# A change to a kernel

A Trainium2 kernel in raw Bass. Each change is traced through the code before it is run; then its result is given, and at the end why.

## The inputs

From the reference program:

~~~python
D_MODEL = 1024
BATCH = 1
SEQ = 128
DEPTH = 2
DEC_BATCH = 1
DEC_SEQ = 256
PAST_LEN = 128
GRID_W = 64
Q_BLOCK = 128
ROPE_BASE = 10000.0
NORM_EPS = 1e-6
DIFF_HEADS = 4
DIFF_QK_DIM = 32
DIFF_V_DIM = 2 * DIFF_QK_DIM
MLA_HEADS = 4
MLA_Q_RANK = 256
MLA_KV_RANK = 128
MLA_NOPE_DIM = 64
MLA_ROPE_DIM = 32
MLA_V_DIM = 64
GQA_HEADS = 8
GQA_KV_HEADS = 2
GQA_HEAD_DIM = 64
GQA_GROUP = GQA_HEADS // GQA_KV_HEADS
MIX_WIDTH = DIFF_HEADS * DIFF_V_DIM + MLA_HEADS * MLA_V_DIM + GQA_HEADS * GQA_HEAD_DIM
IN_SIZES = (DIFF_HEADS * 2 * DIFF_QK_DIM, DIFF_HEADS * 2 * DIFF_QK_DIM, DIFF_HEADS * DIFF_V_DIM,
            MLA_Q_RANK, MLA_KV_RANK, MLA_ROPE_DIM,
            GQA_HEADS * GQA_HEAD_DIM, GQA_KV_HEADS * GQA_HEAD_DIM, GQA_KV_HEADS * GQA_HEAD_DIM)
PEER_HEADS = 8
PEER_N_KEYS = 128
PEER_N_EXPERTS = PEER_N_KEYS * PEER_N_KEYS
PEER_KEY_DIM = 256
PEER_TOPK = 16
PEER_BLOCK = 128
kernel_name = "hybrid_diffusion_peer_trunk_step"
~~~

The reference program's inputs, by name, type and shape:

~~~text
x_prompt: float32 [1, 128, 1024]
x_sample: float32 [1, 256, 1024]
c: float32 [1, 1024]
cache_diff_k: float32 [1, 2, 128, 4, 2, 32]
cache_diff_v: float32 [1, 2, 128, 4, 64]
cache_mla_ckv: float32 [1, 2, 128, 128]
cache_mla_krope: float32 [1, 2, 128, 32]
cache_gqa_k: float32 [1, 2, 128, 2, 64]
cache_gqa_v: float32 [1, 2, 128, 2, 64]
c_ctx: float32 [1024]
w_mod: float32 [2, 1024, 6144]
b_mod: float32 [2, 6144]
w_in: float32 [2, 1024, 1952]
diff_lambda: float32 [2, 4, 32]
diff_subln_g: float32 [2, 64]
mla_q_norm_g: float32 [2, 256]
mla_kv_norm_g: float32 [2, 128]
mla_w_uq: float32 [2, 256, 384]
mla_w_ukv: float32 [2, 128, 512]
gqa_q_norm_g: float32 [2, 64]
gqa_k_norm_g: float32 [2, 64]
w_out: float32 [2, 1024, 1024]
ln1_g: float32 [2, 1024]
ln1_b: float32 [2, 1024]
ln2_g: float32 [2, 1024]
ln2_b: float32 [2, 1024]
peer_wq: float32 [2, 1024, 2048]
peer_keys: float32 [2, 8, 2, 128, 128]
peer_u: float32 [2, 16384, 1024]
peer_v: float32 [2, 16384, 1024]
~~~

## The kernel

This version passes the check below. Parts that the changes do not touch are left out, as marked.

~~~python
import math
from contextlib import ExitStack
import concourse.bass as bass
from concourse import mybir
F32 = mybir.dt.float32
I32 = mybir.dt.int32
U32 = mybir.dt.uint32
ALU = mybir.AluOpType
ACT = mybir.ActivationFunctionType
X = mybir.AxisListType.X
P = 128
D = 1024
KT = D // P
# ... lines 14 to 16 left out
EPS = 1e-6
ALPHA = (2 * L) ** 0.25
N_EXP = 128 * 128
TOPK = 16
R_HEADS = 8
SLOTS = R_HEADS * TOPK
AQ, AK, AV, CQ, CKV, KR, GQ, GK, GV, WIN = 0, 256, 512, 768, 1024, 1152, 1184, 1696, 1824, 1952
CA_K, CA_V, CA_CKV, CA_KR, CA_GK, CA_GV, CA_N = 0, 256, 512, 640, 672, 800, 928
G_Q, G_K, G_SUB, G_KV, G_CQ, G_N = 0, 64, 128, 192, 320, 576
WT = 2048 + 256
IN_T = 8
IN_C = WIN // IN_T
OUT_T = 4
WQ_T = 8
MOD_T = 4
UQ_N = 384
# ... lines 33 to 39 stand in the diff
GELU_C = (2 / math.pi) ** 0.5
RROWS = 2
BLOCKS = {"P": (0,), "S": (1, 2)}
KEYS = {"P": 1, "S": 3}
KV = 3840
# ... lines 45 to 62 stand in the diff
def block_steps(l, s, b):
    out = [("q_t", l, s, b, 0), ("q_rope", l, s, b, 0), ("qm_t", l, s, b, 0)]
    out += [("heads", l, s, b, i) for i in range(MATS + HEAD_TURNS)]
    out += [("mix", l, s, b, 0), ("h_t", l, s, b, 1)]
    out += [("wout", l, s, b, n) for n in range(OUT_T)]
    out += [("ln_x", l, s, b, i) for i in range(3)] + [("ln_h", l, s, b, i) for i in range(2)] + [("h_t", l, s, b, 2)]
    for n in range(WQ_T + 1):
        out += [("route", l, s, b, n)]
        if n >= 2:
            out += [("topk", l, s, b, n - 2)]
        if n - 2 == R_HEADS // 2 - 1:
            out += [("pick", l, s, b, i) for i in (0, 1)]
    return out + [("topk", l, s, b, R_HEADS - 1)] + [("pick", l, s, b, i) for i in (2, 3)] + [("idx_t", l, s, b, 0)]
def mod_steps(l, rows_=range(6)):
    return [("mod", l, "", row, c) for row in rows_ for c in range(MOD_T)]
def fill(steps, fillers, after):
    out, todo, due = [], list(fillers), 0
    for x in steps:
        out.append(x)
        due += after.get(x[0], 0)
        out += todo[:int(due)]
        todo, due = todo[int(due):], due % 1
# ... lines 85 to 91 stand in the diff
        while u < n:
            at = min(n, u // HALF * HALF + HALF)
            out.append(("u", l, "", b, (u, at - u)))
            u = at
            if u % HALF == 0:
# ... lines 97 to 106 stand in the diff
        while v < n:
            at = min(n, v // HALF * HALF + HALF)
            if v % HALF == 0:
                out.append(("wdiag", l, "", b, v // HALF))
            out.append(("v", l, "", b, (v, at - v)))
# ... lines 112 to 146 stand in the diff
    return steps
def rows_wanted(x):
    kind, l, s, b, e = x
    st = {"P": 0, "S": 1}.get(s, int(b > 0))
    if kind == "ln1" and b == 2:
        return ()
    return tuple(16 * l + (2 * r + st if r < 6 else 6 + r) for r in
# ... lines 154 to 169 stand in the diff
        return (e < WQ_T) + (e > 0), 0
    return {"idx_t": (0, 1), "gelu": (0, e), "cond": (0, 1), "mod": (1, 0), "row": (2, 0), "h_t": (0, 2), "win": (1, 0), "k_t": (0, 2), "q_t": (1, 2), "qm_t": (0, 1),
            "cache_t": (0, 2), "kv_mla": (4 + KEYS.get(s, 0), 0), "wout": (1, 0)}.get(kind, (0, 0))
def walk():
    mm = t = slot = 0
    for x in STEPS:
        yield x, mm, t, slot
        a, b = banks_used(x)
        mm, t = mm + a, t + b
# ... lines 179 to 183 left out
def load_plan():
    at = list(enumerate(STEPS))
    tiles = []
    for i, (kind, l, s, b, e) in at:
        if kind == "mod":
            tiles.append([("mod", l, MOD_T * b + e), i, i])
        if kind == "win":
            tiles.append([("win", l, b), i, i])
# ... lines 192 to 196 left out
            tiles.append([("wout", l, e), i, i])
# ... lines 198 to 202 left out
    for n, (what, first, last) in enumerate(tiles):
# ... lines 204 to 210 left out
def trunk_program(nc, t_in, t_out):
    with ExitStack() as ctx:
        def sb(name, shape, dt=F32):
            return ctx.enter_context(nc.sbuf_tensor(name, shape, dt))
        def ps(name, shape):
            return ctx.enter_context(nc.psum_tensor(name, shape, F32))
        def sem(name):
            return ctx.enter_context(nc.semaphore(name))
        expert = sb("expert", [P, RING, D])
        wt = sb("wt", [P, WRING, WT])
# ... lines 221 to 227 stand in the diff
        area = sb("area", [P, AREA])
        cache = sb("cache", [P, CA_N])
        ident = sb("ident", [P, P])
        iota = sb("iota", [P, TOPK])
        rope = sb("rope", [P, 2, 192])
# ... lines 233 to 239 stand in the diff
        mods = sb("mods", [P, D])
        sel = sb("sel", [P, 32])
        plus = sb("plus", [P, 8])
        i16 = sb("i16", [P, 16, TOPK], U32)
        bi = sb("bi", [P, R_HEADS, TOPK], U32)
        bit = sb("bit", [P, SLOTS], U32)
# ... lines 246 to 253 left out
        acc = ps("acc", [P, D])
        mmb = [ps(f"mmb{i}", [P, 512]) for i in range(2)]
        trb = [ps(f"trb{i}", [P, 512]) for i in range(2)]
        ob = [ps(f"ob{i}", [P, 512]) for i in range(2)]
        def cut(t, at, shape):
# ... lines 259 to 265 left out
        def proj(b):
            j = max(b - 1, 0)
            return wide[:, j * WIN:(j + 1) * WIN]
        def part(l, b):
            return (3 * l + b) % 2
        def views(first, last, *shapes):
            out, at = [], first
# ... lines 273 to 278 left out
        qdT, qgT, qmT, qm, cqT, E, ET, od = views(KV, AREA, (2, P), (4, P), (4, P), (UQ_N,), (2, P), (2, 384), (2, 384),
# ... lines 280 to 286 left out
        cond_e = area[0:2 * KT, L * P + P:L * P + 2 * P]
        t1, t2 = tmp[:, 0:640], tmp[:, 640:1280]
        const_in = sem("const_in")
        cache_in = sem("cache_in")
        w_in_slot = [sem(f"w_in_slot{i}") for i in range(WRING)]
        cond_in = sem("cond_in")
# ... lines 293 to 299 stand in the diff
        t_free = sem("t_free")
        sc_full = sem("sc_full")
        nmax_ready = sem("nmax_ready")
        o_full = sem("o_full")
# ... lines 304 to 310 left out
        prep_done = sem("prep_done")
        roped = sem("roped")
        kv_stored = sem("kv_stored")
# ... lines 314 to 317 left out
        landed = [sem(f"landed{i}") for i in range(RING)]
# ... lines 319 to 337 left out
        loads, tile_uses = load_plan()
        mm_after = [mm + banks_used(x)[0] for x, mm, _, _ in walk()]
        block = ctx.enter_context(nc.Block())
        @block.sync
        def _(sp):
            for dst, src in ((ident[:], t_in["ident"]), (cond_rows, t_in["cond"])):
                sp.dma_start(dst, src).then_inc(cond_in, 16)
# ... lines 345 to 355 stand in the diff
                        sp.dma_start(mods[16 * ll + 12:16 * ll + 16, :], t_in["ln"][ll].rearrange("n c d -> (n c) d")
# ... lines 357 to 365 stand in the diff
                        sp.wait_ge(mm_free, mm_after[end])
                    sp.dma_start(cache[:], t_in["cache"][n]).then_inc(cache_in, 16)
            ys = 0
            for b, dst in ((0, t_out["y_prompt"]), (1, t_out["y_sample"][0:P, :]), (2, t_out["y_sample"][P:2 * P, :])):
                ys += 1
                sp.wait_ge(y_ready, ys)
                sp.dma_start(dst, x[:, b, :]).then_inc(y_stored, 16)
            sp.wait_ge(y_stored, 16 * ys)
# ... lines 374 to 381 stand in the diff
            for (kind, l, s, b, e), mm, t, slot in walk():
                if kind == "idx_t":
                    at_idx[l, b] = t
                if kind not in "uv":
                    continue
                k0, n = e
                for k in range(k0, k0 + n):
# ... lines 389 to 397 left out
                    if kind == "u":
                        at = eidx[:, part(l, b), k:k + 1]
                    else:
                        at = eidx_t[:, part(l, b), token(k):token(k) + 1]
                    pool.indirect_dma_start(expert[:, g % RING, :], None, table, bass.IndirectOffsetOnAxis(at, 0)
                                            ).then_inc(landed[g % RING], 16)
        @block.tensor
        def _(pe):
            n = counter()
            tile = 0
            def mm_bank(u):
                if u >= 2:
                    pe.wait_ge(mm_free, u - 1)
                return mmb[u % 2]
# ... lines 412 to 415 left out
            def weights():
                nonlocal tile
                pe.wait_ge(w_in_slot[tile % WRING], 16 * (tile // WRING + 1))
                tile += 1
                return wt[:, (tile - 1) % WRING, :]
            for (kind, l, s, b, e), mm, t, slot in walk():
                B = BLOCKS.get(s, ())
                NB, KB = len(B), KEYS.get(s, 0)
                K = KB * P
                j = max(b - 1, 0)
                cols = slice(j * P, (j + 1) * P)
                if kind == "cond":
                    pe.wait_ge(cond_in, 32)
# ... lines 429 to 445 stand in the diff
                        pe.matmul(mm_bank(mm + half)[:], sel[:, e:e + 1].to_broadcast([P, P]),
                                  mods[:, half * 512:half * 512 + 512], start=True, stop=True).then_inc(mm_full, 1)
                if kind == "h_t":
                    if e == 2:
                        pe.wait_ge(h2_ready, n("h2"))
                        src = h2[:]
                    else:
                        pe.wait_ge(tok_ready, n("tok"))
                        src = tok[:]
                    for half in range(2):
                        bank = t_bank(t + half)
                        for q in range(4):
                            c = 4 * half + q
# ... lines 459 to 471 stand in the diff
                    if e == 0:
                        pe.wait_ge(t_free, t)
# ... lines 474 to 484 stand in the diff
                        m = pe.transpose(bank[:, q * P:(q + 1) * P], p[:, c:c + P], ident[:])
                    m.then_inc(t_full, 1)
                    bank = t_bank(t + 1)
                    pe.transpose(bank[0:96, 0:P], p[:, KR - 64:GQ], ident[:]).then_inc(t_full, 1)
                if kind == "q_t":
                    p = proj(b)
# ... lines 491 to 504 left out
                    m.then_inc(mm_full, 1)
                if kind == "qm_t":
                    if s == "S":
                        pe.wait_ge(roped, n("roped"))
                    else:
                        pe.wait_ge(mm_free, mm)
# ... lines 511 to 522 left out
                if kind == "kv_mla":
                    pe.wait_ge(t_free, t)
                    ukv = weights()[:, 0:UKV_N].rearrange("p (h c) -> p h c", h=4)
                    for h in range(4):
                        bank = mm_bank(mm + h)
                        pe.matmul(bank[0:64, 0:K], ukv[:, h, 0:64], ckvT[:, 0:K], start=True, stop=True
                                  ).then_inc(mm_full, 1)
                    for kb in range(KB):
                        bank = mm_bank(mm + 4 + kb)
                        pe.matmul(bank[:, 0:256], ckvT[:, kb * P:(kb + 1) * P], ukv[:, :, 64:128], start=True, stop=True
                                  ).then_inc(mm_full, 1)
                if kind == "heads":
                    if e == 0:
                        pe.wait_ge(mm_free, mm)
# ... lines 537 to 551 left out
                    def turns(m, u):
                        bank = t_bank(u)
                        pe.wait_ge(mm_free, at_mm[m] + 1)
# ... lines 555 to 558 left out
                    def values(m, kb):
                        own = kb < NB
                        src = proj(B[kb]) if own else cache
# ... lines 562 to 587 left out
                if kind == "route":
                    if e == 0:
                        pe.wait_ge(t_free, t)
                        at_wq = {}
                    if e < WQ_T:
                        bank = mm_bank(mm)
                        w = weights()
# ... lines 595 to 601 stand in the diff
                        use, w = at_wq[e - 1]
                        bank = mm_bank(mm + (e < WQ_T))
                        pe.wait_ge(mm_free, use + 1)
                        for i in range(2):
                            m = pe.matmul(bank[:, i * P:(i + 1) * P], qT[:, (e - 1) % 2, i, :],
                                          w[:, 2048 + i * P:2048 + (i + 1) * P], start=True, stop=True)
                        m.then_inc(mm_full, 1)
# ... lines 609 to 614 left out
                if kind == "v":
                    k0, cnt = e
                    for k in range(k0, k0 + cnt, 4):
# ... lines 618 to 623 left out
                        for i in range(4):
                            pe.wait_ge(landed[(g + i) % RING], 16 * ((g + i) // RING + 1))
                        at = 16 * (1 - h) + 32 * c
# ... lines 627 to 635 left out
        def _(act):
            n = counter()
            def link(ins):
                ins.then_inc(a_seq, 1)
                act.wait_ge(a_seq, n("a_seq"))
            def mm_copy(dst, src_of, u):
                act.wait_ge(mm_full, n("mm_full"))
                act.activation(dst, src_of(mmb[u % 2]), ACT.Copy).then_inc(mm_free, 1)
# ... lines 644 to 647 left out
            act.activation(cond_e, cond_rows, ACT.Exp, scale=-1.0).then_inc(cond_exp, 1)
            for (kind, l, s, b, e), mm, t, slot in walk():
                B = BLOCKS.get(s, ())
                NB, KB = len(B), KEYS.get(s, 0)
                K = KB * P
                j = max(b - 1, 0)
# ... lines 654 to 666 stand in the diff
                        act.wait_ge(mm_free, mm)
                    act.sem_inc(mm_free, 1)
                if kind == "row":
                    k = n("rows") - 1
                    if k >= RROWS:
                        act.wait_ge(rows_used, k - RROWS + 1)
                    for half in range(2):
                        mm_copy(rows[:, k % RROWS, half * 512:half * 512 + 512], lambda bk: bk[:], mm + half)
# ... lines 675 to 695 stand in the diff
                    act.activation(kdT[:, :, cols], bank[:, 0:256].rearrange("p (a c) -> p a c", a=2), ACT.Copy)
                    act.activation(kgT[:, cols], bank[:, 256:384], ACT.Copy)
                    act.activation(ckvT[:, cols], bank[:, 384:512], ACT.Copy).then_inc(t_free, 1)
                    bank = t_wait(t + 1)
                    for h in range(4):
                        m = act.activation(kmT[64:96, h, cols], bank[64:96, 0:P], ACT.Copy)
# ... lines 702 to 713 left out
                if kind == "qm_t":
                    bank = t_wait(t)
                    act.activation(qmT[0:96], bank[0:96, :].rearrange("p (a c) -> p a c", a=4), ACT.Copy,
                                   scale=SCALE[8]).then_inc(t_free, 1)
# ... lines 718 to 732 left out
                if kind == "heads":
# ... lines 734 to 738 left out
                    at_mm[e] = mm
                    m = e - 1
                    if 0 <= m < MATS:
                        act.wait_ge(nmax_ready, n("nmax"))
                        act.activation(E[:, m % 2, 0:K], mmb[at_mm[m] % 2][:, 0:K], ACT.Exp, bias=neg_max[:, m:m + 1],
# ... lines 744 to 749 stand in the diff
                    if e < WQ_T:
                        mm_copy(qT[:, e % 2], lambda bk: bk[:, 0:256].rearrange("p (i c) -> p i c", i=2), mm)
                    if e > 0:
                        head = n("head") - 1
# ... lines 754 to 757 left out
                if kind == "pick" and e % 2 == 1:
                    act.wait_ge(gate_diff, n("gate"))
                    half = gate[:, part(l, b), e // 2 * SLOTS // 2:(e // 2 + 1) * SLOTS // 2]
                    act.activation(half, half, ACT.Exp).then_inc(gate_exp, 1)
                if kind == "u" and e[0] == 0:
# ... lines 763 to 768 stand in the diff
                if kind == "idx_t":
                    if 3 * l + b >= 2:
                        act.wait_ge(slot_done, SLOTS * (3 * l + b - 1))
# ... lines 772 to 786 left out
            act.wait_ge(kv_stored, n("kv_out", 0))
        @block.vector
        def _(v):
            n = counter()
            def link(ins):
                ins.then_inc(v_seq, 1)
# ... lines 793 to 800 stand in the diff
                    link(v.tensor_tensor(t, dst, dst, ALU.mult))
                    link(v.scalar_tensor_tensor(out=t, in0=t, scalar=-0.5, in1=val, op0=ALU.mult, op1=ALU.mult))
                    link(v.scalar_tensor_tensor(out=dst, in0=t, scalar=1.5, in1=dst, op0=ALU.add, op1=ALU.mult))
            def normed(dst, src):
                for c in range(2):
                    link(v.bn_stats(small[:, 16 + 6 * c:22 + 6 * c], src[:, c * 512:(c + 1) * 512]))
# ... lines 807 to 825 stand in the diff
                                         ALU.mult))
            def rotate(p3, groups, half, table):
                w = 2 * half
                cos, sin = table[:, 0:w], table[:, w:2 * w]
                a = t1[:, 0:groups * w].rearrange("p (g w) -> p g w", w=w)
                c = t2[:, 0:groups * w].rearrange("p (g w) -> p g w", w=w)
                link(v.tensor_tensor(a, p3, cos.unsqueeze(1).to_broadcast([P, groups, w]), ALU.mult))
                link(v.tensor_tensor(c[:, :, 0:half], p3[:, :, half:w],
                                     sin[:, 0:half].unsqueeze(1).to_broadcast([P, groups, half]), ALU.mult))
                link(v.tensor_tensor(c[:, :, half:w], p3[:, :, 0:half],
                                     sin[:, half:w].unsqueeze(1).to_broadcast([P, groups, half]), ALU.mult))
                link(v.tensor_tensor(p3, a, c, ALU.add))
            def row():
                k = n("row") - 1
                v.wait_ge(mm_free, at_row[k] + 2)
# ... lines 841 to 855 left out
            v.tensor_tensor(cond_rows, cond_rows, cond_e, ALU.mult).then_inc(cond_silu, 1)
            v.wait_ge(mods_in, 16 * 3 * L)
            link(v.tensor_scalar(mods[:], mods[:], plus[:, 4:5], None, ALU.add))
            def lambdas():
                v.wait_ge(const_in, 16 * N_CONST)
# ... lines 861 to 872 left out
            full = 0
            for (kind, l, s, b, e), mm, t, slot in walk():
                B = BLOCKS.get(s, ())
                NB, KB = len(B), KEYS.get(s, 0)
                K = KB * P
                p = proj(b) if kind == "prep" else None
                full += banks_used((kind, l, s, b, e))[0] if kind != "heads" else 0
# ... lines 880 to 895 stand in the diff
                        gain_row, shift_row = row(), row()
                    link(v.tensor_tensor(tok[:], tok[:], gain_row, ALU.mult))
                    v.tensor_tensor(tok[:], tok[:], shift_row, ALU.add).then_inc(tok_ready, 1)
                    v.wait_ge(tok_ready, n("tok"))
# ... lines 900 to 917 stand in the diff
                    v.wait_ge(mm_free, mm)
                    rotate(qm.rearrange("p (h d) -> p h d", d=96)[:, :, 64:96], 4, 16, rope[:, b - 1, 0:64])
                    v.sem_inc(roped, 1)
                if kind == "heads":
# ... lines 922 to 929 left out
                    for m0 in {11: (0,), 19: (8,), 22: (16,)}.get(e, ()):
# ... lines 931 to 933 left out
                        link(v.reciprocal(small[:, 46:46 + cnt], row_sum[:, m0:m0 + cnt]))
                        dst = od if m0 == 0 else tok[:, 64 * (m0 - 4):64 * (m0 - 4 + cnt)]
                        v.tensor_tensor(dst.rearrange("p (h d) -> p h d", d=64),
                                        ob[use % 2][:, 0:64 * cnt].rearrange("p (h d) -> p h d", d=64),
# ... lines 938 to 950 stand in the diff
                    y = tok[:]
                    if e == 0:
                        v.wait_ge(mm_free, mm)
                        link(v.tensor_tensor(y, y, row(), ALU.mult))
# ... lines 955 to 978 left out
                if kind == "topk":
                    v.wait_ge(mm_free, at_scores[e] + 1)
# ... lines 981 to 1039 left out
                if kind == "u":
# ... lines 1041 to 1043 left out
                    for k in range(k0, k0 + cnt):
                        g = slot + k - k0
                        r = g % RING
                        v.wait_ge(landed[r], 16 * (g // RING + 1))
                        v.tensor_tensor_reduce(expert[:, r, :], expert[:, r, :], acc[:], 1.0, 0.0,
                                               ALU.mult, ALU.add, dots[:, k:k + 1]).then_inc(dot_ready, 1)
                if kind == "gelu":
# ... lines 1051 to 1055 left out
                    v.tensor_tensor(poly, poly, xs, ALU.mult).then_inc(tanh_in, 1)
# ... lines 1057 to 1062 left out
                    v.tensor_tensor(acts[:, sl], th, gate[:, part(l, b), sl], ALU.mult).then_inc(act_ready, 1)
                if kind == "idx_t":
                    at_idx_t = t
                if kind == "fin":
                    z = tmp[:, 0:D]
                    if e == 0:
                        r = row()
                        v.wait_ge(slot_done, SLOTS * (3 * l + b + 1))
                        v.tensor_tensor(z, acc[:], r, ALU.mult).then_inc(acc_read, 1)
                        v.wait_ge(acc_read, n("acc"))
                        v.sem_inc(rows_used, 1)
                    if e == 1:
                        link(v.scalar_tensor_tensor(out=z, in0=x[:, b, :], scalar=ALPHA, in1=z,
                                                    op0=ALU.mult, op1=ALU.add))
                        normed(z, z)
                    if e == 2:
                        link(v.tensor_tensor(z, z, row(), ALU.mult))
                        link(v.tensor_tensor(x[:, b, :], z, row(), ALU.add))
# ... lines 1081 to 1087 stand in the diff
    import numpy as np
    layers, rows, cols = w.shape
    v = w.reshape(layers, rows // P, P, cols // width, width)
    return np.ascontiguousarray(v.transpose(0, 3, 2, 1, 4)).reshape(layers, cols // width, P, rows // P * width)
# ... lines 1092 to 1103 left out
def kernel(x_prompt, x_sample, c, cache_diff_k, cache_diff_v, cache_mla_ckv, cache_mla_krope,
# ... lines 1105 to 1118 left out
    arrays = {
        "ident": np.eye(P, dtype=np.float32),
        "iota": np.tile(np.arange(TOPK, dtype=np.float32), (P, 1)),
# ... lines 1122 to 1141 left out
    t_in = {k: nc.dram_tensor(f"in_{k}", v.shape, F32, kind="ExternalInput").ap() for k, v in arrays.items()}
    t_out = {k: nc.dram_tensor(f"out_{k}", shape, F32, kind="ExternalOutput").ap() for k, shape in _OUTS}
# ... lines 1144 to 1150 left out
~~~

## The check

Each version is built for the chip and then run in the instruction-level simulator with its race detector on. The run must end, and the outputs must be finite and agree with the reference within bounds. A version can fail by a data race, a semaphore race, a deadlock, NaN or inf, wrong values, a read of memory that it has not written, or a refusal by the build. The simulator fills memory that was never written with NaN and refuses most reads of bytes that still belong to an earlier tile.

## Change 1, to the kernel above

~~~diff
--- before.py
+++ after.py
@@ -33,7 +33,7 @@
 UKV_N = 512
 MATS = 20
 SCALE = [32 ** -0.5] * 8 + [96 ** -0.5] * 4 + [64 ** -0.5] * 8
-RING = 15
+RING = 14
 WRING = 3
 HALF = SLOTS // 2
 STRIP = 16 + 33 * 15 + 33
@@ -45,18 +45,30 @@
 AREA = KV + 3968
 def lambda_init(l):
     return 0.8 - 0.6 * math.exp(-0.3 * l)
-COST = {"mod": 4, "ln1": 3, "win": 7, "prep": 3, "k_t": 2, "q_t": 4, "q_rope": 1, "qm_t": 1, "cache_t": 2,
-        "kv_mla": 5, "heads": 2.5, "mix": 3, "h_t": 2, "wout": 4, "ln_x": 3, "ln_h": 3, "route": 6.5, "topk": 2,
-        "pick": 3, "fin": 3, "idx_t": 1, "row": 1}
+COST = {"mod": 2.8, "ln1": (5.5, 2.8), "h_t": 2.5, "win": 6.8, "prep": (1.2, 7, 2.6, 3), "k_t": 2, "q_t": 4, "q_rope": 1.5,
+        "qm_t": 1, "cache_t": 2, "kv_mla": 5, "heads": 2, "mix": 1, "wout": 3.6, "ln_x": (2.5, 5.2, 2.5),
+        "ln_h": (5.2, 2.5), "route": 1.5, "topk": 4.7, "pick": (4.4, 6.5, 4.4, 6.5), "fin": (1.3, 6.5, 2.5), "idx_t": 1}
+def cost_of(x):
+    c = COST[x[0]]
+    return c[x[4]] if type(c) is tuple else c
 PREP_PIECES = {"P": 2, "S": 4}
 HEAD_TURNS = 3
-def common_steps(l, s):
+WIN_ORDER = (3, 4, 5, 6, 7, 0, 1, 2)
+def ln1_steps(l, s, b):
+    return [("ln1", l, s, b, 0), ("ln1", l, s, b, 1), ("h_t", l, s, b, 0)]
+def win_steps(l, s):
     out = []
-    for b in BLOCKS[s]:
-        out += [("ln1", l, s, b, 0), ("ln1", l, s, b, 1), ("h_t", l, s, b, 0)]
-    out += [("win", l, s, n, 0) for n in range(IN_T)]
-    for b in BLOCKS[s]:
-        out += [("prep", l, s, b, i) for i in range(PREP_PIECES[s])] + [("k_t", l, s, b, 0)]
+    for n in WIN_ORDER:
+        out.append(("win", l, s, n, 0))
+        if n == 4:
+            out += [("prep", l, s, b, 0) for b in BLOCKS[s]]
+        if n == 7:
+            out += [("prep", l, s, b, i) for b in BLOCKS[s] for i in range(1, max(PREP_PIECES[s] - 1, 2))]
+    if s == "S":
+        out += [("prep", l, s, b, 3) for b in BLOCKS[s]]
+    return out
+def key_steps(l, s):
+    out = [("k_t", l, s, b, 0) for b in BLOCKS[s]]
     if s == "S":
         out += [("cache_t", l, s, 0, 0)]
     return out + [("kv_mla", l, s, 0, 0)]
@@ -85,7 +97,7 @@
     return out + todo
 def weave(l, b, during_u, during_v):
     out = []
-    cost, done = sum(COST[x[0]] for x in during_u), 0
+    cost, done = sum(cost_of(x) for x in during_u), 0
     u = 0
     def u_to(n):
         nonlocal u
@@ -97,10 +109,10 @@
                 out.append(("gelu", l, "", b, u // HALF - 1))
     for x in during_u:
         out.append(x)
-        done += COST[x[0]]
+        done += cost_of(x)
         u_to(int(SLOTS * done / cost))
     u_to(SLOTS)
-    cost, done = sum(COST[x[0]] for x in during_v), 0
+    cost, done = sum(cost_of(x) for x in during_v), 0
     v = 0
     def v_to(n):
         nonlocal v
@@ -112,35 +124,35 @@
             v = at
     for x in during_v:
         out.append(x)
-        done += COST[x[0]]
+        done += cost_of(x)
         v_to(int(HALF // 2 * done / cost) * 4)
     v_to(SLOTS)
     return out + [("fin", l, "", b, 0)]
 def fin_rest(l, b):
     return [("fin", l, "", b, i) for i in (1, 2)]
+def early_mod(x):
+    return x[0] == "mod" and x[1] == 0 and x[3] < 5
 def plan():
-    prompt = common_steps(0, "P") + block_steps(0, "P", 0)
-    steps = [("cond", 0, "", 0, 0)] + mod_steps(0, (0,)) + [prompt.pop(0)] + mod_steps(0, (1,))
+    p, s1, s2 = ln1_steps(0, "P", 0), ln1_steps(0, "S", 1), ln1_steps(0, "S", 2)
+    win = win_steps(0, "P")
+    steps = [("cond", 0, "", 0, 0)] + mod_steps(0, (1,)) + p[:1] + mod_steps(0, (0,)) + p[1:]
+    steps += win[:1] + s1[:1] + win[1:2] + s1[1:2] + win[2:5] + s1[2:] + s2[:1] + win[5:6] + s2[1:2] + win[6:9] + s2[2:] + win[9:]
+    prompt = key_steps(0, "P") + block_steps(0, "P", 0)
     cut = prompt.index(("pick", 0, "P", 0, 1)) + 1
-    between = {"ln1": 1, "prep": 1, "k_t": 1, "q_t": 1, "mix": 2, "ln_x": 1, "ln_h": 1}
-    steps += fill(prompt[:cut], mod_steps(0, (2, 3, 4)), {**between, "ln1": 2})
-    def to_win(l, s):
-        common = common_steps(l, s)
-        at = common.index(("win", l, s, IN_T - 1, 0)) + 1
-        return common[:at], common[at:]
+    steps += fill(prompt[:cut], mod_steps(0, (2, 3, 4)), {"k_t": 1, "q_t": 1, "heads": 0.45})
     def to_mix(l, s, b):
         own = block_steps(l, s, b)
         at = own.index(("wout", l, s, b, 0))
         return own[:at], own[at:]
-    early, late = to_win(0, "S")
-    steps += weave(0, 0, prompt[cut:] + mod_steps(0, (5,)) + early, late + block_steps(0, "S", 1))
+    steps += weave(0, 0, prompt[cut:] + mod_steps(0, (5,)) + win_steps(0, "S"),
+                   key_steps(0, "S") + block_steps(0, "S", 1))
     early, late = to_mix(0, "S", 2)
     steps += weave(0, 1, fin_rest(0, 0) + early, late + mod_steps(1, (0, 1)))
-    early, late = to_win(1, "P")
-    steps += weave(0, 2, fin_rest(0, 1) + fill(early, mod_steps(1, (2, 3)), {"win": 1}),
-                   fill(late + block_steps(1, "P", 0), mod_steps(1, (4, 5)), between))
-    early, late = to_win(1, "S")
-    steps += weave(1, 0, fin_rest(0, 2) + early, late + block_steps(1, "S", 1))
+    steps += weave(0, 2, fin_rest(0, 1) + fill(ln1_steps(1, "P", 0) + win_steps(1, "P"), mod_steps(1, (2, 3)), {"win": 1}),
+                   fill(key_steps(1, "P") + block_steps(1, "P", 0), mod_steps(1, (4, 5)),
+                        {"k_t": 1, "q_t": 1, "heads": 0.25, "mix": 1}))
+    steps += weave(1, 0, fin_rest(0, 2) + ln1_steps(1, "S", 1) + ln1_steps(1, "S", 2) + win_steps(1, "S"),
+                   key_steps(1, "S") + block_steps(1, "S", 1))
     early, late = to_mix(1, "S", 2)
     steps += weave(1, 1, fin_rest(1, 0) + early, late)
     steps += weave(1, 2, fin_rest(1, 1), []) + fin_rest(1, 2)
@@ -154,16 +166,31 @@
                  {("ln1", 1): (1, 0), ("ln_x", 0): (2,), ("ln_x", 2): (6, 7), ("ln_h", 1): (4, 3),
                   ("fin", 0): (5,), ("fin", 2): (8, 9)}.get((kind, e), ()))
 def with_rows(steps):
-    out = []
-    for x in steps:
-        rows = [("row", x[1], "", 0, j) for j in rows_wanted(x)]
-        at = len(out) - (out[-1:] != [] and out[-1][0] != "mod")
-        out[at:at] = rows
-        out.append(x)
-    return out
+    def after(i, x):
+        kind, l, s, b, e = x
+        if kind == "fin":
+            return i - 2 if e == 0 else steps.index((kind, l, s, b, 0))
+        if kind == "ln1":
+            return steps.index((kind, l, s, b, 0)) - 1
+        return steps.index({0: ("wout", l, s, b, OUT_T - 2), 2: ("ln_x", l, s, b, 0)}[e] if kind == "ln_x" else
+                           ("ln_x", l, s, b, 2))
+    put, released = {}, []
+    for i, x in enumerate(steps):
+        for j in rows_wanted(x):
+            mods = [m for m, y in enumerate(steps) if y[0] == "mod" and y[1] == j // 16 and y[3] == j % 16 // 2]
+            at = max([after(i, x)] + mods[-1:]) + 1
+            done = steps.index(x[:3] + (2, 1)) if x[0] == "ln1" and x[2] == "S" else i
+            assert at <= i and (len(released) < RROWS or released[-RROWS] < at), (x, j)
+            released.append(done)
+            put.setdefault(at, []).append(("row", x[1], "", 0, j))
+    return [y for i, x in enumerate(steps) for y in put.get(i, []) + [x]]
 STEPS = with_rows(plan())
+MODS = [x for x in STEPS if x[0] == "mod"]
+EARLY = sum(early_mod(x) for x in MODS)
 def banks_used(x):
     kind, l, s, i, e = x
+    if early_mod(x):
+        return 0, 0
     if kind == "heads":
         return int(e < MATS), int(2 <= e < MATS + 2)
     if kind == "route":
@@ -221,7 +248,7 @@
         rows = sb("rows", [P, RROWS, D])
         x = sb("x", [P, 3, D])
         h2 = sb("h2", [P, D])
-        hT = sb("hT", [P, KT, 2 * P])
+        hT = sb("hT", [P, KT, 3 * P])
         wide = sb("wide", [P, 4096])
         tok = sb("tok", [P, D])
         tmp = sb("tmp", [P, 1280])
@@ -233,7 +260,7 @@
         gain = sb("gain", [P, L, G_N])
         neglam = sb("neglam", [P, L])
         small = sb("small", [P, 64])
-        newton = sb("newton", [P, 20])
+        newton = sb("newton", [P, 24])
         neg_max = sb("neg_max", [P, MATS])
         row_sum = sb("row_sum", [P, MATS])
         csp = sb("csp", [P, KT, 62])
@@ -293,7 +320,9 @@
         rows_used = sem("rows_used")
         mods_zero = sem("mods_zero")
         mods_in = sem("mods_in")
+        mod_full = sem("mod_full")
         mod_added = sem("mod_added")
+        x_in = sem("x_in")
         mm_full = sem("mm_full")
         mm_free = sem("mm_free")
         t_full = sem("t_full")
@@ -345,11 +374,15 @@
             for i, (_, _, ring, n, what) in enumerate(loads):
                 if ring == "tile":
                     if n >= WRING:
-                        sp.wait_ge(mm_free, mm_after[tile_uses[n - WRING][2]])
+                        last = tile_uses[n - WRING][2]
+                        if early_mod(STEPS[last]):
+                            sp.wait_ge(mod_added, MODS.index(STEPS[last]) + 1)
+                        else:
+                            sp.wait_ge(mm_free, mm_after[last])
                     src = t_in["w_" + what[0]][what[1], what[2]]
                     sp.dma_start(wt[:, n % WRING, 0:src.shape[-1]], src).then_inc(w_in_slot[n % WRING], 16)
-                if i == WRING - 1:
-                    sp.wait_ge(mods_zero, 2)
+                if i == 0:
+                    sp.wait_ge(mods_zero, 1)
                     for ll in range(L):
                         for st in range(2):
                             sp.dma_start(mods[16 * ll + st:16 * ll + 12:2, :], t_in["b_mod"][ll]).then_inc(mods_in, 16)
@@ -357,9 +390,11 @@
                                      ).then_inc(mods_in, 16)
                     for dst, src in ((x[:, 0, :], t_in["x_prompt"]), (gain[:], t_in["gain"].partition_broadcast(P)),
                                      (dlam, t_in["dlam"].partition_broadcast(P)), (rope[:], t_in["rope"]),
-                                     (iota[:], t_in["iota"]), (x[:, 1, :], t_in["x_sample"][0:P, :]),
-                                     (x[:, 2, :], t_in["x_sample"][P:2 * P, :])):
+                                     (iota[:], t_in["iota"])):
                         sp.dma_start(dst, src).then_inc(const_in, 16)
+                if i == 2 * MOD_T - 1:
+                    for dst, src in ((x[:, 1, :], t_in["x_sample"][0:P, :]), (x[:, 2, :], t_in["x_sample"][P:2 * P, :])):
+                        sp.dma_start(dst, src).then_inc(x_in, 16)
                 if ring == "cache":
                     if n > 0:
                         end = max(i for i, y in enumerate(STEPS) if y[0] == "wout" and y[1] == n - 1 and y[3] == 2 and y[4] == 0)
@@ -374,8 +409,8 @@
         @block.gpsimd
         def _(pool):
             table = t_in["experts"].rearrange("e (h d) -> (e h) d", h=2)
+            pool.memset(mods[:], 0.0).then_inc(mods_zero, 1)
             pool.memset(csp[:], 0.0).then_inc(mods_zero, 1)
-            pool.memset(mods[:], 0.0).then_inc(mods_zero, 1)
             pool.memset(strip[:], 0.0).then_inc(strip_zero, 1)
             halves = 0
             at_idx = {}
@@ -429,17 +464,20 @@
                     pe.wait_ge(cond_silu, 1)
                     pe.transpose(t_bank(t)[:, 0:16], cond_rows, ident[0:16, 0:16]).then_inc(t_full, 1)
                 if kind == "mod":
-                    if l == 0 and b == 0 and e == 0:
+                    k = n("mods") - 1
+                    early = early_mod((kind, l, s, b, e))
+                    if k == 0:
                         pe.wait_ge(t_free, 1)
-                    bank = mm_bank(mm)
+                    if early and k >= 2:
+                        pe.wait_ge(mod_added, k - 1)
+                    bank = acc[:, k % 2 * 512:k % 2 * 512 + 256] if early else mm_bank(mm)
                     w = weights()
                     at = 30 - 16 * l - 2 * b
-                    n("mods")
                     for kt in range(KT):
                         q = 32 * (kt % 4)
                         m = pe.matmul(bank[q:q + 32, 0:256], csp[:, kt, at:at + 32], w[:, kt * 256:(kt + 1) * 256],
                                       start=kt < 4, stop=kt >= 4, skip_group_check=True)
-                    m.then_inc(mm_full, 1)
+                    m.then_inc(mod_full if early else mm_full, 1)
                 if kind == "row":
                     pe.wait_ge(mod_added, n("mods", 0))
                     for half in range(2):
@@ -459,13 +497,13 @@
                             m = pe.transpose(bank[:, q * P:(q + 1) * P], src[:, c * P:(c + 1) * P], ident[:])
                         m.then_inc(t_full, 1)
                 if kind == "win":
-                    if b == 0:
+                    if b == WIN_ORDER[0]:
                         pe.wait_ge(t_free, t)
                     bank = mm_bank(mm)
                     w = weights()
                     for jj in range(NB):
                         for kt in range(KT):
-                            m = pe.matmul(bank[:, jj * 256:jj * 256 + IN_C], hT[:, kt, jj * P:(jj + 1) * P],
+                            m = pe.matmul(bank[:, jj * 256:jj * 256 + IN_C], hT[:, kt, B[jj] * P:(B[jj] + 1) * P],
                                           w[:, kt * IN_C:(kt + 1) * IN_C], start=kt == 0, stop=kt == KT - 1)
                     m.then_inc(mm_full, 1)
                 if kind == "wout":
@@ -474,11 +512,12 @@
                     bank = mm_bank(mm)
                     w = weights()
                     for kt in range(KT):
-                        m = pe.matmul(bank[:, 0:256], hT[:, kt, cols], w[:, kt * 256:(kt + 1) * 256],
+                        m = pe.matmul(bank[:, 0:256], hT[:, kt, b * P:(b + 1) * P], w[:, kt * 256:(kt + 1) * 256],
                                       start=kt == 0, stop=kt == KT - 1)
                     m.then_inc(mm_full, 1)
                 if kind == "k_t":
                     pe.wait_ge(prep_done, n("prep"))
+                    pe.wait_ge(mm_free, mm)
                     p = proj(b)
                     bank = t_bank(t)
                     for q, c in enumerate((AK, AK + P, GK, CKV)):
@@ -595,7 +634,7 @@
                         for i in range(2):
                             for kt in range(KT):
                                 m = pe.matmul(bank[:, i * P:(i + 1) * P], w[:, kt * 256 + i * P:kt * 256 + (i + 1) * P],
-                                              hT[:, kt, cols], start=kt == 0, stop=kt == KT - 1)
+                                              hT[:, kt, b * P:(b + 1) * P], start=kt == 0, stop=kt == KT - 1)
                         m.then_inc(mm_full, 1)
                         at_wq[e] = mm, w
                     if e > 0:
@@ -654,13 +693,15 @@
                 cols = slice(j * P, (j + 1) * P)
                 if kind == "cond":
                     bank = t_wait(t)
-                    act.wait_ge(mods_zero, 1)
+                    act.wait_ge(mods_zero, 2)
                     act.activation(csp[:, :, 30:32], bank[:, 0:16].rearrange("p (s c) -> p c s", s=2), ACT.Copy
                                    ).then_inc(t_free, 1)
                 if (kind, l, b, e) == ("ln1", 0, 0, 0):
                     act.wait_ge(lam_dots, 2 * L)
                     act.activation(small[:, 8:8 + 2 * L], small[:, 0:2 * L], ACT.Exp).then_inc(lam_exp, 1)
-                if kind == "mod":
+                if kind == "mod" and early_mod((kind, l, s, b, e)):
+                    n("mods")
+                elif kind == "mod":
                     n("mm_full")
                     act.wait_ge(mod_added, n("mods"))
                     if mm > 0:
@@ -675,21 +716,14 @@
                 if kind == "h_t":
                     for half in range(2):
                         bank = t_wait(t + half)
-                        act.activation(hT[:, 4 * half:4 * half + 4, cols],
+                        act.activation(hT[:, 4 * half:4 * half + 4, b * P:(b + 1) * P],
                                        bank[:].rearrange("p (a c) -> p a c", a=4), ACT.Copy).then_inc(t_free, 1)
                 if kind == "win":
-                    if b == 0 and s == "S":
+                    if b == WIN_ORDER[0] and s == "S":
                         act.wait_ge(kv_stored, n("kv_out", 0))
                     dst = wide[:, 0:NB * WIN].rearrange("p (j c) -> p j c", j=NB)[:, :, b * IN_C:(b + 1) * IN_C]
                     mm_copy(dst, lambda bk: bk[:, 0:NB * 256].rearrange("p (j c) -> p j c", j=NB)[:, :, 0:IN_C], mm)
-                if kind == "prep" and e == PREP_PIECES[s] - 1 and s == "P":
-                    act.wait_ge(prep_done, n("prep_out"))
-                    p = proj(b)
-                    for name, c0, c1 in (("diff_k", AK, AV), ("diff_v", AV, CQ), ("mla_ckv", CKV, KR),
-                                         ("mla_krope", KR, GQ), ("gqa_k", GK, GV), ("gqa_v", GV, WIN)):
-                        act.dma_start(t_out[name][l], p[:, c0:c1]).then_inc(kv_stored, 16)
-                        n("kv_out", 16)
-                if kind == "prep" and e == PREP_PIECES[s] - 1 and s == "S":
+                if kind == "prep" and e == PREP_PIECES[s] - 1:
                     n("prep_out")
                 if kind == "k_t":
                     bank = t_wait(t)
@@ -744,6 +778,14 @@
                                        accum_out=row_sum[:, m:m + 1]).then_inc(mm_free, 1)
                     if 2 <= e < MATS + 2:
                         turned(e - 2, t)
+                if kind == "wout" and e == 0 and s == "P":
+                    act.wait_ge(prep_done, n("prep_out", 0))
+                    act.wait_ge(mm_free, mm)
+                    p = proj(b)
+                    for name, c0, c1 in (("diff_k", AK, AV), ("diff_v", AV, CQ), ("mla_ckv", CKV, KR),
+                                         ("mla_krope", KR, GQ), ("gqa_k", GK, GV), ("gqa_v", GV, WIN)):
+                        act.dma_start(t_out[name][l], p[:, c0:c1]).then_inc(kv_stored, 16)
+                        n("kv_out", 16)
                 if kind == "wout":
                     mm_copy(tok[:, e * 256:(e + 1) * 256], lambda bk: bk[:, 0:256], mm)
                 if kind == "route":
@@ -763,6 +805,8 @@
                     act.wait_ge(h2_ready, 3 * l + b + 1)
                     if 3 * l + b > 0:
                         act.wait_ge(acc_read, 3 * l + b)
+                    else:
+                        act.wait_ge(mod_added, EARLY)
                     for half in range(2):
                         cs = slice(half * 512, half * 512 + 512)
                         act.activation(acc[:, cs], h2[:, cs], ACT.Copy).then_inc(h_placed, 1)
@@ -793,8 +837,11 @@
                 v.wait_ge(v_seq, n("v_seq"))
             def inv_sqrt(dst, src, scale):
                 w = src.shape[-1]
-                val, t = newton[:, 0:w], newton[:, 10:10 + w]
-                link(v.tensor_scalar(val, src, scale, EPS, ALU.mult, ALU.add))
+                link(v.tensor_scalar(newton[:, 0:w], src, scale, EPS, ALU.mult, ALU.add))
+                newton_steps(dst)
+            def newton_steps(dst):
+                w = dst.shape[-1]
+                val, t = newton[:, 0:w], newton[:, 12:12 + w]
                 link(v.tensor_scalar(t.bitcast(U32), val.bitcast(U32), 1, None, ALU.logical_shift_right))
                 link(v.tensor_scalar(dst.bitcast(U32), t.bitcast(U32), -1.0, float(0x5F3759DF), ALU.mult, ALU.add))
                 for _ in range(3):
@@ -807,19 +854,18 @@
                 link(v.bn_aggr(small[:, 28:30], small[:, 16:28]))
                 inv_sqrt(small[:, 30:31], small[:, 29:30], 1.0)
                 link(v.tensor_scalar(dst, src, small[:, 28:29], small[:, 30:31], ALU.subtract, ALU.mult))
-            def rms(p, c0, c1, g0, l):
+            def squares(p, c0, c1, dst):
                 link(v.tensor_tensor_reduce(t1[:, 0:c1 - c0], p[:, c0:c1], p[:, c0:c1], 1.0, 0.0,
-                                            ALU.mult, ALU.add, small[:, 32:33]))
-                inv_sqrt(small[:, 33:34], small[:, 32:33], 1.0 / (c1 - c0))
-                link(v.scalar_tensor_tensor(out=p[:, c0:c1], in0=p[:, c0:c1], scalar=small[:, 33:34],
+                                            ALU.mult, ALU.add, dst))
+            def rms(p, c0, c1, g0, l, scale):
+                link(v.scalar_tensor_tensor(out=p[:, c0:c1], in0=p[:, c0:c1], scalar=scale,
                                             in1=gain[:, l, g0:g0 + c1 - c0], op0=ALU.mult, op1=ALU.mult))
+            def head_squares(p, heads):
+                w = heads * 64
+                link(v.tensor_tensor(t1[:, 0:w], p, p, ALU.mult))
+                link(v.tensor_reduce(small[:, 34:34 + heads], t1[:, 0:w].rearrange("p (h d) -> p h d", d=64), X, ALU.add))
             def head_rms(p, heads, gains):
-                w = heads * 64
-                a = t1[:, 0:w].rearrange("p (h d) -> p h d", d=64)
                 p3 = p.rearrange("p (h d) -> p h d", d=64)
-                link(v.tensor_tensor(t1[:, 0:w], p, p, ALU.mult))
-                link(v.tensor_reduce(small[:, 34:34 + heads], a, X, ALU.add))
-                inv_sqrt(small[:, 34:34 + heads], small[:, 34:34 + heads], 1.0 / 64)
                 link(v.tensor_tensor(p3, p3, small[:, 34:34 + heads].unsqueeze(2).to_broadcast([P, heads, 64]), ALU.mult))
                 for h0, h1, g in gains:
                     link(v.tensor_tensor(p3[:, h0:h1], p3[:, h0:h1], g.unsqueeze(1).to_broadcast([P, h1 - h0, 64]),
@@ -880,16 +926,23 @@
                 if kind == "mod":
                     k = n("mods") - 1
                     cs_ = slice(e * 256, e * 256 + 256)
-                    v.wait_ge(mm_full, full)
+                    if k < EARLY:
+                        v.wait_ge(mod_full, k + 1)
+                        src = acc[:, k % 2 * 512:k % 2 * 512 + 256]
+                    else:
+                        v.wait_ge(mm_full, full)
+                        src = mmb[mm % 2][:, 0:256]
                     if k > 0:
                         v.wait_ge(mod_added, k)
-                    v.tensor_tensor(mods[:, cs_], mods[:, cs_], mmb[mm % 2][:, 0:256], ALU.add).then_inc(mod_added, 1)
+                    v.tensor_tensor(mods[:, cs_], mods[:, cs_], src, ALU.add).then_inc(mod_added, 1)
                 if kind == "row":
                     at_row.append(mm)
                 if (kind, l, b, e) == ("ln1", 0, 0, 0):
                     lambdas()
                 if kind == "ln1" and e == 0:
                     v.wait_ge(t_free, t)
+                    if l == 0 and b > 0:
+                        v.wait_ge(x_in, 32)
                     normed(tok[:], x[:, b, :])
                 if kind == "ln1" and e == 1:
                     if b == B[0]:
@@ -900,18 +953,28 @@
                     if b == B[-1]:
                         v.sem_inc(rows_used, 2)
                 if kind == "prep":
+                    if e != 2:
+                        v.wait_ge(mm_free, mm)
+                    at = 58 + 2 * max(b - 1, 0)
+                    two = small[:, at:at + 2]
                     if e == 0:
-                        v.wait_ge(mm_free, mm)
-                        rms(p, CQ, CKV, G_CQ, l)
-                        rms(p, CKV, KR, G_KV, l)
+                        squares(p, CQ, CKV, two[:, 0:1])
+                        squares(p, CKV, KR, two[:, 1:2])
                     if e == 1:
+                        head_squares(p[:, GQ:GV], 10)
+                        link(v.tensor_scalar(newton[:, 0:1], two[:, 0:1], 1.0 / (CKV - CQ), EPS, ALU.mult, ALU.add))
+                        link(v.tensor_scalar(newton[:, 1:2], two[:, 1:2], 1.0 / (KR - CKV), EPS, ALU.mult, ALU.add))
+                        link(v.tensor_scalar(newton[:, 2:12], small[:, 34:44], 1.0 / 64, EPS, ALU.mult, ALU.add))
+                        newton_steps(small[:, 32:44])
+                        rms(p, CQ, CKV, G_CQ, l, small[:, 32:33])
+                        rms(p, CKV, KR, G_KV, l, small[:, 33:34])
                         head_rms(p[:, GQ:GV], 10, ((0, 8, gain[:, l, G_Q:G_K]), (8, 10, gain[:, l, G_K:G_SUB])))
                     tb = rope[:, max(b - 1, 0), :]
                     if e == 2:
+                        rotate(p[:, GQ:GV].rearrange("p (g w) -> p g w", w=64), 10, 32, tb[:, 64:192])
+                    if e == 3:
                         rotate(p[:, AQ:AV].rearrange("p (g w) -> p g w", w=32), 16, 16, tb[:, 0:64])
                         rotate(p[:, KR:GQ].rearrange("p (g w) -> p g w", w=32), 1, 16, tb[:, 0:64])
-                    if e == 3:
-                        rotate(p[:, GQ:GV].rearrange("p (g w) -> p g w", w=64), 10, 32, tb[:, 64:192])
                     if e == PREP_PIECES[s] - 1:
                         v.sem_inc(prep_done, 1)
                 if kind == "q_rope" and s == "S":
@@ -938,13 +1001,18 @@
                                         small[:, 46:46 + cnt].unsqueeze(2).to_broadcast([P, cnt, 64]),
                                         ALU.mult).then_inc(o_free, 1)
                         v.wait_ge(o_free, use + 1)
+                    diff = tok[:, 0:256]
+                    if e == 13:
+                        pair = od.rearrange("p (h c d) -> p h c d", c=2, d=64)
+                        link(v.scalar_tensor_tensor(out=diff.rearrange("p (h d) -> p h d", d=64), in0=pair[:, :, 1],
+                                                    scalar=neglam[:, l:l + 1], in1=pair[:, :, 0],
+                                                    op0=ALU.mult, op1=ALU.add))
+                        head_squares(diff, 4)
+                    if e == 15:
+                        inv_sqrt(small[:, 34:38], small[:, 34:38], 1.0 / 64)
+                    if e == 17:
+                        head_rms(diff, 4, ((0, 4, gain[:, l, G_SUB:G_KV]),))
                 if kind == "mix":
-                    pair = od.rearrange("p (h c d) -> p h c d", c=2, d=64)
-                    dst = tok[:, 0:256]
-                    link(v.scalar_tensor_tensor(out=dst.rearrange("p (h d) -> p h d", d=64), in0=pair[:, :, 1],
-                                                scalar=neglam[:, l:l + 1], in1=pair[:, :, 0],
-                                                op0=ALU.mult, op1=ALU.add))
-                    head_rms(dst, 4, ((0, 4, gain[:, l, G_SUB:G_KV]),))
                     v.sem_inc(tok_ready, 1)
                     n("tok")
                 if kind == "ln_x":
@@ -1081,7 +1149,7 @@
                         v.sem_inc(rows_used, 2)
                         if l == L - 1:
                             v.sem_inc(y_ready, 1)
-N_CONST = 7
+N_CONST = 5
 _OUTS = (("y_prompt", (P, D)), ("y_sample", (2 * P, D)), ("diff_k", (L, P, 256)), ("diff_v", (L, P, 256)),
          ("mla_ckv", (L, P, 128)), ("mla_krope", (L, P, 32)), ("gqa_k", (L, P, 128)), ("gqa_v", (L, P, 128)))
 def _tiled(w, width):
~~~

### Trace

1. Inventory, in diff order.
- `RING` 15 to 14: `expert`, `landed`.
- `COST`/`cost_of`, `WIN_ORDER`, `win_steps`, `key_steps`: order of win, prep and ln1.
- `weave` uses `cost_of`. `plan` is reordered, and mods are now filled between `heads` steps.
- `with_rows` places rows earlier, under an assert. `early_mod` steps use 0 mm banks.
- `hT` is [P, KT, 3P]; `newton` has 24 columns.
- New semaphores `mod_full`, `x_in`. SP waits and constant loads move; the Pool memsets are swapped.
- PE: early mods go to `acc`; `hT` is indexed by b; `k_t` gains a wait.
- ACT: early mods are skipped, the kv stores move to wout, and the first u waits for `EARLY`.
- DVE: rms is split (`squares`, `newton_steps`, small 58 to 61), the diff norm moves into heads 13/15/17, and `N_CONST` is 5.

2. Space. `hT` grows by 8 * 128 * 4 = 4096 bytes per partition, the ring shrinks by 4096, and `newton` grows by 16. The net is +16 bytes; the total cannot be formed from the printed lines. In `newton`, w = 12 gives val 0:12 and t 12:24, which fits.

3. Early mods. Rows 0 to 4 of layer 0 are 20 steps, so `EARLY` = 20. Mod k writes `acc` bank k % 2. For k = 0 PE waits `t_free` 1, k = 1 takes the other bank, and k = 2 waits `mod_added` 1, which is the add of mod 0. k = 19 waits 18. DVE waits `mod_full` k + 1. ACT writes `acc` at the first u only after `act.wait_ge(mod_added, EARLY)`. This use of `acc` is ordered.

4. Are all early mods before late ones? The prompt fill gives 1 + 1 + int(23 * 0.45) = 12 mods, which is exactly rows 2, 3 and 4. Row 5 follows in `weave(0, 0)`. `k < EARLY` and `early_mod` agree.

5. Start-up loads. SP waits `mods_zero` 1, now met by the mods memset, which Pool issues first; ACT waits 2, covering csp. Five constants match `N_CONST = 5`. `x_in` reaches 32 from two DMAs issued at i = 7, and DVE waits 32 before the first sample ln1. The load at i = 7 is tile 6, which waits `mod_added` 4 for tile 3, so there is no cycle there.

6. Win order. IN_C = 244. After tiles 3 and 4, columns 732 to 1219 exist; prep 0 reads 768 to 1151. After tile 7, columns to 1951 exist; prep 1 reads and writes inside 768 to 1823, while tiles 0 to 2 write 0 to 731. Prep 3 waits `mm_free` for all wins. `k_t` now has `pe.wait_ge(mm_free, mm)`, covering AK. Disjoint or ordered.

7. `hT`. Sample h_t steps write blocks 1 and 2 while prompt wins read `B[jj] * P` = block 0. Sample wins wait `t_free` t at tile 3. No overlap.

8. Rows ring. First trips: row 2 goes before ln1 0, row 0 before ln1 1. Sample rows (k = 2, 3) need `rows_used` 1 and 2, which prompt ln1 1 raises by 2. The prompt ln_x row (k = 4) needs 3, given by sample ln1 of b = 2. For ln_x 2, the second row has `released[-2]` = ln_x 0, which is below at. The assert holds on the cases tried.

9. Kv stores at wout: `prep_done` and `mm_free` mm are waited, and sample win tile 3 waits `kv_stored`. The DMA reads finish before the overwrite.

10. Norm in heads: `od` is written at e = 11 and waited through `o_free`; e = 13, 15, 17 then run in DVE order with links. Small 34:38 is touched by no printed step in between. Gelu's scratch lines are left out.

11. Late mods inside heads. `weave(0, 2)` has `fill(key_steps(1, "P") + block_steps(1, "P", 0), mod_steps(1, (4, 5)), {"k_t": 1, "q_t": 1, "heads": 0.25, "mix": 1})`. The counts are 1 + 1 + 5 + 1 = 8. The heads ones fall after e = 3, 7, 11, 15 and 19, since `due` reaches 1.0 after four heads steps. These have l = 1, so `early_mod` is false and each takes one mm bank. The old fill never placed a mod after a heads step.

12. When does a heads bank get freed? `banks_used` gives heads e one mm bank for e < 20. On ACT, `at_mm[e] = mm` and `m = e - 1`; the exp of matrix m reads `mmb[at_mm[m] % 2]` and does `.then_inc(mm_free, 1)`. So the bank of heads e is freed in ACT's step e + 1.

13. Run it. Let u be the mm index of heads 3. ACT at heads 3 runs the exp of matrix 2, whose bank is u - 1, so `mm_free` reaches u. The next mm user is the mod, with mm = u + 1; u/v steps may lie between and use no mm bank. PE takes `mm_bank(u + 1)`, waiting `mm_free` >= u: met. DVE adds and raises `mod_added`: met. ACT then passes `mod_added` and, mm being above 0, runs `act.wait_ge(mm_free, mm)`, that is >= u + 1.

14. Could anything else supply increment u + 1? It belongs to the exp of matrix 3, issued by ACT at heads 4, behind this wait on the same in-order queue. The printed raisers of `mm_free` are `mm_copy`, the mod `sem_inc` and the exp, all on ACT. Lines 734 to 738 are left out, but one bank per heads step against one exp increment leaves no spare. ACT waits on itself.

15. Does the prompt of layer 0 meet this sooner? Its mods between heads are early ones: ACT only counts `n("mods")`, with no wait. `weave(0, 1)` appends its mods after the block, and the win mods in `weave(0, 2)` follow completed copies. So the first blocked point is layer 1, prompt, after heads 3. PE's `turns` for matrix 3 then also waits `at_mm[3] + 1`, and the rest stops behind it.

16. Weighing: the earlier hunks close on their waits. The self-wait of ACT in step 13 depends on no timing and holds on every schedule, so it outranks possible races in unseen scratch. The forecast is that the run stops in layer 1 with ACT waiting on `mm_free`.

Verdict before the run: it deadlocks (chance of passing: 4 in 100).

### Result

The version deadlocked.

~~~text
DeadlockException: Deadlock detected!
simulate(): machine quiescent with 12 timeline(s) still parked — deadlock:
  Core 0: ACT waits for an instruction of its own.
  Core 0: ACT is stuck at I-13947 (EventSemaphore, just before kernel.py:777): mm_free (Sem113) is 244 and must be >= 245. ACT I-13947 (EventSemaphore, just before kernel.py:777) would add 1, but ACT is stuck at it; 197 more instructions would add to it.
  Core 0: SP is stuck at I-293 (DMACopy, kernel.py:383): mm_free (Sem113) is 244 and must be >= 246. ACT I-13947 (EventSemaphore, just before kernel.py:777) would add 1, but ACT is stuck at it; 197 more instructions would add to it.
  Core 0: PE is stuck at I-9811 (Matmult, kernel.py:589): mm_free (Sem113) is 244 and must be >= 245. ACT I-13947 (EventSemaphore, just before kernel.py:777) would add 1, but ACT is stuck at it; 197 more instructions would add to it.
  Core 0: DVE is stuck at I-17564 (TensorReduce, kernel.py:991): sc_full (Sem116) is 64 and must be >= 65. PE I-9811 (Matmult, kernel.py:589) would add 1, but PE is stuck at it; 55 more instructions would add to it.
  Core 0: PL is stuck at I-3081 (RegisterMove, just before kernel.py:437): slot_done (Sem154) is 272 and
~~~

## Trying a fix

Steps 12 to 14 found it: ACT waits for `mm_free` 245 with 244 reached, and the missing increment is the exp of matrix 3, queued behind that wait. PE's 245 is the bank after the mod. The only printed call that puts late mods between `heads` steps is the fill of `weave(0, 2)`.

~~~diff
--- before.py
+++ after.py
@@ -151,5 +151,5 @@
     steps += weave(0, 2, fin_rest(0, 1) + fill(ln1_steps(1, "P", 0) + win_steps(1, "P"), mod_steps(1, (2, 3)), {"win": 1}),
                    fill(key_steps(1, "P") + block_steps(1, "P", 0), mod_steps(1, (4, 5)),
-                        {"k_t": 1, "q_t": 1, "heads": 0.25, "mix": 1}))
+                        {"k_t": 1, "q_t": 1, "mix": 2, "ln_x": 1, "ln_h": 1}))
     steps += weave(1, 0, fin_rest(0, 2) + ln1_steps(1, "S", 1) + ln1_steps(1, "S", 2) + win_steps(1, "S"),
                    key_steps(1, "S") + block_steps(1, "S", 1))
~~~

No late mod now meets an unreleased `heads` bank; the early mods keep their places between heads. The counts are 1 + 1 + 2 + 3 + 1 = 8: row 4 ends at `mix`, before `ln_h` wants it, and row 5 before `fin`. The assert in `with_rows` should hold, and no memory is added. The main risk is a fault later in layer 1 that the deadlock hid, in the row ring or in left-out scratch lines. Chance of passing: 84 in 100.

The patched version passed the check.

The run confirms the cause. The count of eight mods comes from the code: `fill` appends whatever its table leaves over, so a pass does not test the count. The run does not prove each new position alone, and the patched version was not run on a chip. The patch cures the fault. It gives up the spread of five layer-1 mods over the heads, keeping the early ones there. ACT could instead hold back such a mod's wait on `mm_free` and its release until after the pending exp in its next heads step (not run).

## Why change 1 failed

After a heads step, ACT may wait for all earlier mm banks only if it has already issued the exp that frees that heads bank, and it issues that exp one heads step later. The rule comes from the code: `m = e - 1` against `act.wait_ge(mm_free, mm)`. Before the change the `between` table held no `heads` entry, so no mod followed a heads step. The Trainium skill's PSUM page calls ScalarE's queue strict FIFO, so a chip would hang too (not run).

The trace in hindsight. The forecast was right. Steps 11 to 14 decided it.

One detail is off. Step 15 says "PE's `turns` for matrix 3 then also waits"; PE never gets that far. It stops at I-9811, which would add to `sc_full`, so it is the score matmul of heads 4.

The result settles step 14's doubt over the left-out lines, since no spare increment came, and step 15's claim that layer 0 passes. The patched version retains the early mods and split norms, and its rows are still placed by the new `with_rows`; step 10 rested partly on left-out scratch lines.

To carry over. When a schedule change puts a bank-using step inside a software-pipelined stage, check whether the engine that frees the previous bank does so only in its next step, behind a wait that the inserted step puts on the same in-order queue.
